# A change to a kernel

A Trainium2 kernel in Tile for eight cores. Each change is traced through the code before it is run; then its result is given, and at the end why.

## The inputs

From the reference program:

~~~python
D_MODEL = 1024
BATCH = 1
SEQ = 256
DEPTH = 2
GRID_W = 64
CTX_LEN = 256
D_FF = 2816
FFN_RES = 0.5
N_MOD = 9
EPS = 1e-6
CONV_CH = 512
CONV_GROUPS = 8
CONV_WIDTH = 31
NA_HEADS = 8
NA_HEAD_DIM = 64
NA_WIDTH = NA_HEADS * NA_HEAD_DIM
NA_WIN_R = 8
NA_WIN_C = 16
EVEN_IN = 2 * CONV_CH + 3 * NA_WIDTH
MIX_WIDTH = CONV_CH + NA_WIDTH
SC_WIDTH = D_MODEL
SC_CONV = 3
N_EVEN = (DEPTH + 1) // 2
N_ODD = DEPTH // 2
kernel_name = "hybrid_conformer_natten_shortconv_dit"
_first_inputs = setup_float32
_narrow_inputs = setup_float32
~~~

The reference program's inputs, by name, type and shape, before any split over the cores:

~~~text
x: bfloat16 [1, 256, 1024]
c: bfloat16 [1, 1024]
ctx: bfloat16 [1, 256, 1024]
c_ctx: bfloat16 [1024]
w_mod: bfloat16 [2, 1024, 9216]
b_mod: bfloat16 [2, 9216]
norm_g: bfloat16 [2, 6, 1024]
ff1_w_gu: bfloat16 [2, 1024, 5632]
ff1_w_down: bfloat16 [2, 2816, 1024]
ff2_w_gu: bfloat16 [2, 1024, 5632]
ff2_w_down: bfloat16 [2, 2816, 1024]
ev_w_in: bfloat16 [1, 1024, 2560]
ev_w_out: bfloat16 [1, 1024, 1024]
ev_dw_w: bfloat16 [1, 31, 512]
ev_dw_b: bfloat16 [1, 512]
ev_ln_g: bfloat16 [1, 512]
ev_ln_b: bfloat16 [1, 512]
ev_rpb: bfloat16 [1, 8, 15, 31]
od_w_in: bfloat16 [1, 1024, 3072]
od_conv_w: bfloat16 [1, 3, 1024]
od_w_out: bfloat16 [1, 1024, 1024]
~~~

## The kernel

This version passes the check below. Parts that the changes do not touch are left out, as marked.

~~~python
import numpy as np
import ml_dtypes
from concourse import mybir
import concourse.bass as bass
RG = [list(range(8))]
BF = mybir.dt.bfloat16
F32 = mybir.dt.float32
I32 = mybir.dt.int32
ALU = mybir.AluOpType
ACTF = mybir.ActivationFunctionType
AX = mybir.AxisListType
EPS = 1e-6
ALL8 = ("core_a", "core_b", "hbm")
MAGIC = 1597374464.0
C2, C1, C0 = 0.38859636, -1.278046, 1.88943646
RK1, RK2 = C1 / C2, C0 / C2
MS = (128, 128, 96)
def input_shard_spec():
    return {
        "ff1_w_down": (None, ALL8, None),
        "ff2_w_down": (None, ALL8, None),
        "ev_dw_w": (None, None, ALL8),
        "ev_dw_b": (None, ALL8),
        "ev_ln_g": (None, ALL8),
        "ev_ln_b": (None, ALL8),
        "ev_rpb": (None, ALL8, None, None),
        "od_conv_w": (None, None, ALL8),
        "od_w_out": (None, ALL8, None),
    }
def _consts():
# ... lines 31 to 34 left out
    cen = np.tile(np.eye(64, dtype=np.float32) - 1.0 / 64.0, (2, 1))
# ... lines 36 to 50 left out
def kernel(tc, ins, outs):
# ... lines 52 to 55 left out
    with es:
        pool = es.enter_context(tc.sbuf_pool(name="sb", bufs=1))
        rot = es.enter_context(tc.sbuf_pool(name="rot", bufs=2))
        pp = es.enter_context(tc.psum_pool(name="pp", bufs=1))
        dram = es.enter_context(tc.tile_pool(name="dr", bufs=1, space=bass.MemoryType.DRAM))
        pid = nc.sync.partition_id()
        def load(out, in_):
            return nc.sync.dma_start(out=out, in_=in_)
        def mm(out, lhsT, rhs, start, stop):
            nc.tensor.matmul(out, lhsT, rhs, start=start, stop=stop)
        def TT(out, a, b, op):
            nc.vector.tensor_tensor(out, a, b, op=op)
        class Lazy:
            def __init__(self, *a, **k):
                self.a, self.t = (a, k), None
            def __getitem__(self, i):
                if self.t is None:
                    self.t = rot.tile(*self.a[0], **self.a[1])
                return self.t[i]
        DEP = mybir.DependencyInfo(mybir.DependencyClass.Sync, mybir.DependencyReason.DATA)
        todo = []
        ev_w = {}
        LAT = {"PE": 0.19, "DVE": 0.13, "ACT": 0.13, "DMA": 0.3, None: 0.0}
        eng_free = {e: 0.0 for e in LAT}
        slots = {"gu": [0.0] * 3, "dn": [0.0], "Y": [0.0], "S": [0.0], "M": [0.0]}
        procs = []
        cur = [None]
        class Ev:
            def __init__(self, t=None):
                self.t = t
            def set(self):
                self.t = cur[0].done
        class Proc:
            def __init__(self, gen, t, prio):
                self.gen, self.t, self.done, self.prio = gen, t, t, prio
                self.req = (None, 0.0, (), None, False)
        logs = []
        def log(k, what):
            logs.append((round(cur[0].done, 1), k, what))
        def spawn(gen, prio=0.0, t=None):
            procs.append(Proc(gen, t if t is not None else (cur[0].done if cur[0] else 0.0), prio))
        def use(eng, dur, evs=(), need=None, nb=False):
            return (eng, dur, evs, need, nb)
        def wait(*evs):
            return (None, 0.0, evs, None, False)
        def D(n, evs=(), nb=False):
            return ("DVE", 0.069 + 0.00104 * n, evs, None, nb)
        def A(n, evs=(), nb=False):
            return ("ACT", 0.06 + 0.00083 * n, evs, None, nb)
        def PEu(n, evs=(), need=None, nb=False):
            return ("PE", 0.059 * n, evs, need, nb)
        def rel(*names):
            for nm in names:
                slots[nm].append(cur[0].done)
        def run():
            while procs:
                best = None
                for p in procs:
                    eng, dur, evs, need, nb, boost = (p.req + (0.0,))[:6]
                    if any(e.t is None for e in evs) or (need and not slots[need]):
                        continue
                    st = max([p.t, eng_free[eng] if eng else 0.0] + [e.t for e in evs] + ([min(slots[need])] if need else []))
                    key = (st + (p.prio + boost if eng else -1.0), st)
                    if best is None or key < best[0]:
                        best = (key, st, p)
                if best is None or (best[2].prio >= 5 and todo and best[1] > max(q.t for q in procs) + 1.0):
                    assert todo, "planner: nothing can run"
                    issue()
                    continue
                if all(q.prio >= 5 for q in procs):
                    return
                _, st, p = best
                eng, dur, evs, need, nb = p.req[:5]
                if need:
                    slots[need].remove(min(slots[need]))
                if eng:
                    eng_free[eng] = st + dur
                p.done = st + dur + LAT[eng]
                p.t = st if nb else p.done
                cur[0] = p
                try:
                    p.req = next(p.gen)
                except StopIteration:
                    procs.remove(p)
                if eng == "DVE":
                    cur[0] = p
                    tick()
        sp_free = [3.6]
        def issue(ev=None):
            item = todo.pop(0)
            dur, fn = item if isinstance(item, tuple) else (0.05, item)
            ld = fn()
            now = cur[0].done if cur[0] else 0.0
            sp_free[0] = max(sp_free[0], now) + 0.46
            eng_free["DMA"] = max(eng_free["DMA"], sp_free[0] + 0.7) + dur
            if ev is not None:
                tc.add_manual_dep(ld.ins, ev.name, DEP, reason="pace")
            for e, left in list(ev_w.values()):
                if e.t is None and len(todo) <= left[0]:
                    e.t = eng_free["DMA"] + 0.4
        def pump(n, ev=None):
            for _ in range(n):
                if todo and ev is None:
                    issue()
        def tick():
            now = cur[0].done
            if not todo or not ev_w["W12"][0] or eng_free["DMA"] > now + 1.3 or sp_free[0] > now + 0.3:
                return
            for ins in reversed(nc.cur_bb.bb.instructions[-6:]):
                if ins.engine == mybir.EngineType.DVE:
                    issue(ins)
                    return
        def group(nm):
            ev_w[nm] = (Ev(), [len(todo)])
        def need(nm):
            return ev_w[nm][0]
        cvals = _consts().astype(ml_dtypes.bfloat16)
        cdram = nc.inline_tensor(cvals, name="ctab")
        ctab = pool.tile([128, cvals.shape[1] - 256], BF, name="ctab")
        ctb2 = pool.tile([128, 256], BF, name="ctb2")
        cc_row = pool.tile([16, 128], BF, name="cc_row")
        nc.scalar.dma_start(out=cc_row[0:8, :], in_=ins["c"][0, :].rearrange("(t f) -> t f", t=8))
        nc.scalar.dma_start(out=cc_row[8:16, :], in_=ins["c_ctx"][:].rearrange("(t f) -> t f", t=8))
        xt = {}
        tokt = Lazy([128, 2, 2, 1024], BF, name="tok", tag="sh1", bufs=1)
        for i, (nm, src) in enumerate((("x", x_in), ("c", ctx_in))):
            for a in range(2):
                xt[nm, a] = tokt[:, i, a, :]
        for a in range(2):
            nc.scalar.dma_start(out=xt["x", a], in_=x_in[0, a * 128:(a + 1) * 128, :])
        load(ctb2[:], cdram[:, 0:256])
        o = 0
        def cut(n):
            nonlocal o
            a = ctab[:, o:o + n]
            o += n
            return a
        anti, wmask, cen, o64, epsr = [cut(n) for n in (128, 256, 64, 64, 16)]
        ident, ones = ctb2[:, 0:128], ctb2[:, 128:256]
        def wm_tile(l, lo, n, nm, tag):
            t = Lazy([128, 8, n], BF, name=nm, tag=tag, bufs=1)
            b = pool.tile([1, n], BF, name=nm + "b")
            src = ins["w_mod"][l].rearrange("(k p) n -> p k n", p=128)
            def ld(ks):
                return (ks.stop - ks.start) * 128 * n * 2 / 330e3, lambda: load(t[:, ks, :], src[:, ks, bass.ds(pid * n + lo, n)])
            return (t, b), [lambda: load(b[:], ins["b_mod"][l:l + 1, bass.ds(pid * n + lo, n)])], ld
        wm0, ldb, ld = wm_tile(0, 0, 256, "wm0", "wma")
        ld(slice(0, 8))[1]()
        ldb[0]()
        def ffn_w(l, which):
            if (l, which) == (1, 2):
                gu = [Lazy([128, 8, 704], BF, name="gu12", tag="sh1", bufs=1)] * 2
            elif (l, which) == (0, 1):
                gu = [pool.tile([128, 4, 704], BF, name=f"gu01{kh}") for kh in range(2)]
            else:
                gu = [pool.tile([128, 8, 704], BF, name=f"gu{l}{which}")] * 2
            dn = pool.tile([128, 3, 1024], BF, name=f"dn{l}{which}") if (l, which) != (1, 2) else Lazy([128, 3, 1024], BF, name="dn12", tag="sh3", bufs=1)
            src = ins[f"ff{which}_w_gu"][l].rearrange("(k p) n -> p k n", p=128)
            two = gu[0] is not gu[1]
            def G(k, lo, n):
                return gu[k // 4][:, k % 4 if two else k, lo:lo + n]
            for kh in range(2):
                for g in range(2):
                    ks = slice(kh * 4, kh * 4 + 4)
                    kd = slice(0, 4) if two else ks
                    todo.append((1.09, lambda ks=ks, kd=kd, g=g, kh=kh: load(gu[kh][:, kd, g * 352:g * 352 + 352], src[:, ks, bass.ds(pid * 352 + g * 2816, 352)])))
            dsrc = ins[f"ff{which}_w_down"][l]
            for a in range(2):
                todo.append((0.8, lambda a=a: load(dn[:, a, :], dsrc[a * 128:(a + 1) * 128, :])))
            todo.append((0.58, lambda: load(dn[0:96, 2, :], dsrc[256:352, :])))
            return G, dn
        W01 = ffn_w(0, 1)
        gn = pool.tile([96, 128], BF, name="gn")
        load(gn[:], ins["norm_g"].rearrange("l j (t f) -> (l j t) f", f=128))
        pump(1)
        todo.append((0.41, lambda: load(ctab[:], cdram[:, 256:])))
        for a in range(2):
            todo.append((0.8, lambda a=a: load(xt["c", a], ctx_in[0, a * 128:(a + 1) * 128, :])))
        group("ctx")
        wm1, ldb, ld = wm_tile(0, 2048, 384, "wm1", "wma")
        todo += ldb + [ld(slice(4 * i, 4 * i + 4)) for i in range(2)]
        group("wm1")
        own = pool.tile([64, 1024], BF, name="own")
        for i, src in enumerate((x_in, ctx_in)):
            for h in range(2):
                todo.append((0.5, lambda i=i, h=h, src=src: load(own[i * 32 + h * 16:i * 32 + h * 16 + 16, :], src[0, bass.ds(pid * 16 + h * 128, 16), :])))
        group("own")
        small = pool.tile([22, 128], BF, name="small")
        nc.gpsimd.memset(small[:], 0.0)
        nc.gpsimd.dma_start(out=small[0:16, 0:64], in_=ins["ev_dw_w"][0, 0:16, :])
        nc.gpsimd.dma_start(out=small[0:15, 64:128], in_=ins["ev_dw_w"][0, 16:31, :])
        for i, nm in enumerate(("ev_dw_b", "ev_ln_g", "ev_ln_b")):
            nc.gpsimd.dma_start(out=small[16 + i:17 + i, 0:64], in_=ins[nm][:, :])
        nc.gpsimd.dma_start(out=small[19:22, :], in_=ins["od_conv_w"][0, :, :])
        tp = pool.tile([15, 128], BF, name="tp")
        nc.gpsimd.memset(tp[:], 0.0)
        nc.gpsimd.dma_start(out=tp[:, 48:79], in_=ins["ev_rpb"][0, 0, :, :])
        tpd = dram.tile([15, 128], BF, name="tpd")
        todo.append(lambda: load(tpd[:, :], tp[:]))
        evw = Lazy([128, 8, 5, 64], BF, name="evw", tag="sh3", bufs=1)
        esrc = ins["ev_w_in"][0].rearrange("(k p) n -> p k n", p=128)
        for j in range(5):
            todo.append((0.73, lambda j=j: load(evw[:, :, j, :], esrc[:, :, bass.ds(pid * 64 + 512 * j, 64)])))
        brev = [pool.tile([128, 4, 64], BF, name=f"brev{t}") for t in range(2)]
        for r in range(4):
            s = tpd[:, :]
            ap = bass.AP(s.tensor, s.offset + (7 - r) * 128, [[1, 64], [128, 4], [1, 64]])
            todo.append(lambda r=r, ap=ap: load(brev[r // 2][(r % 2) * 64:(r % 2) * 64 + 64, :, :], ap))
        evo = pool.tile([128, 1024], BF, name="evo")
        for j in range(2):
            todo.append(lambda j=j: load(evo[64 * j:64 * j + 64, :], ins["ev_w_out"][0, bass.ds(pid * 64 + 512 * j, 64), :]))
        n_early = len(todo)
        group("ev")
        W02 = ffn_w(0, 2)
        group("W02")
        wm1b, ldb, ld = wm_tile(0, 5120, 512, "wm1b", "wma")
        todo += ldb + [ld(slice(4 * i, 4 * i + 4)) for i in range(2)]
        group("wm1b")
        wm2, ldb, ld = wm_tile(1, 0, 1152, "wm2", "wmd")
        todo += ldb + [ld(slice(i, i + 1)) for i in range(8)]
        group("wm2")
        W11 = ffn_w(1, 1)
        group("W11")
        odw = Lazy([128, 8, 3, 128], BF, name="odw", tag="sh2", bufs=1)
        osrc = ins["od_w_in"][0].rearrange("(k p) n -> p k n", p=128)
        for j in range(3):
            for kh in range(2):
                todo.append((0.73, lambda j=j, kh=kh: load(odw[:, 4 * kh:4 * kh + 4, j, :], osrc[:, 4 * kh:4 * kh + 4, bass.ds(pid * 128 + 1024 * j, 128)])))
        odo = pool.tile([128, 1024], BF, name="odo")
        todo.append((0.8, lambda: load(odo[:], ins["od_w_out"][0, :, :])))
        group("od")
        W12 = ffn_w(1, 2)
        group("W12")
        for e, left in ev_w.values():
            left[0] = len(todo) - left[0]
        def bc_t(v):
            return v.unsqueeze(2).to_broadcast([128, 8, 16])
        def bc_k(r):
            return r.unsqueeze(1).to_broadcast([128, 8, 16])
        def t16(nm, dt=F32, bufs=3):
            return rot.tile([128, 8, 16], dt, name=nm, tag=nm, bufs=bufs)
        def g_rsqrt(src, n, res, parts=128, tag="rs", free=None):
            bufs = 1 if n > 16 else 4
            yield D(n)
            y0 = rot.tile([128, n], I32, name=tag + "y0", tag=tag + "y0", bufs=bufs)
            nc.vector.tensor_scalar(y0[0:parts], src.bitcast(I32), -0.5, MAGIC, op0=ALU.mult, op1=ALU.add)
            yf = y0[0:parts].bitcast(F32)
            t = rot.tile([128, n], F32, name=tag + "t", tag=tag + "t", bufs=bufs)
            yield D(n)
            TT(t[0:parts], yf, yf, ALU.mult)
            yield D(n)
            TT(t[0:parts], t[0:parts], src, ALU.mult)
            if free:
                rel(free)
            yield D(n)
            nc.vector.scalar_tensor_tensor(t[0:parts], t[0:parts], RK1, t[0:parts], op0=ALU.add, op1=ALU.mult)
            out = rot.tile([128, n], F32, name=tag + "o", tag=tag + "o", bufs=bufs)
            yield D(n)
            nc.vector.scalar_tensor_tensor(out[0:parts], t[0:parts], RK2, yf, op0=ALU.add, op1=ALU.mult)
            res.append(out)
        def g_xch(out, in_, pattern, stream, kind, ev=None, n=0, dma=0.73):
            with tc.collective(replica_groups=RG, shared_outs=[out], sems=1, stream=stream) as cc:
                (recv,) = cc.sems
                inc = cc.remote_dma_broadcast_einops(out, in_, remote_sem=recv, **{kind: pattern})
                cc.wait_inc(recv, inc, acquire=[out])
            t0 = cur[0].done
            eng_free["DMA"] = max(eng_free["DMA"], t0 + 0.4) + dma
            yield use(None, eng_free["DMA"] + LAT["DMA"] - t0)
            log(stream, "xch %s trig %.1f" % (kind, t0))
        def g_list(items, ev, res=None):
            for eng, dur, fn in items:
                yield use(eng, dur)
                x = fn()
                if res is not None:
                    res.append(x)
            ev.set()
        def g_mod(wm, n, nm, stream, res, npump, evs=()):
            t, b = wm
            nch = n // 128
            for j in range(nch):
                yield use("PE", 0.35, evs, need="M" if j == 0 else None, nb=True)
                if j == 0:
                    ps = pp.tile([128, nch, 2], F32, name="ps_" + nm, tag="M")
# ... lines 339 to 343 left out
            s = pool.tile([128, nch, 2], F32, name="s_" + nm)
            evi = nc.vector.tensor_copy(s[:], ps[:])
            rel("M")
            ev = pool.tile([128, 8, nch, 2], F32, name="e_" + nm)
            yield from g_xch(ev[:], s[:], "R p n c -> S p R n c", stream, "repeat", evi, npump, 0.1)
            res.append(ev[:].rearrange("p r n c -> p (r n) c").rearrange("p (k t) c -> p k t c", t=8))
        def svec(m1, g, nm):
            v = pool.tile([128, 8], F32, name=nm)
            nc.vector.scalar_tensor_tensor(v[:], m1, 1.0, g, op0=ALU.add, op1=ALU.mult)
            return v
        def avec(m2, g, f, nm):
            v = pool.tile([128, 8], F32, name=nm)
            nc.vector.scalar_tensor_tensor(v[:], m2, f, g, op0=ALU.mult, op1=ALU.mult)
            return v
        def mulvec(x, y, nm):
            v = pool.tile([128, 8], F32, name=nm)
            TT(v[:], x[:], y[:], ALU.mult)
            return v
        def g_down(rhs, lhs, nk, st, n, res, evs0, evs1):
            js = ((0, 1, 2, 3), (4, 5, 6, 7))
            first = True
            for part, evs in (([list(range(nk - 1))] if nk > 1 else []) and [(list(range(nk - 1)), evs0)]) + [([nk - 1], evs1)]:
                yield PEu(8 * len(part), evs, "dn" if first else None)
                if first:
                    ps = [pp.tile([128, len(g), 128], F32, name="dnps", tag="dn", bufs=2) for g in js]
                    first = False
                for g, p in zip(js, ps):
                    for jj, j in enumerate(g):
                        for i in part:
                            mm(p[:, jj, :], lhs(i, j), rhs(i), i == 0 and (jj == 0 or nk == 1), i == nk - 1 and (jj == len(g) - 1 or nk == 1))
            snd = rot.tile([128, 8, 8, 16], BF, name="snd" + st, tag="snd" + st, bufs=2 if st in "AB" else 1)
            def ev(gi, a, b, eng):
                def f():
                    g = js[gi]
                    o = snd[:, :, g[a]:g[b - 1] + 1, :].rearrange("p d j t -> p j d t")
                    i_ = ps[gi][:, a:b, :].rearrange("p j (d t) -> p j d t", t=16)
                    return nc.scalar.copy(o, i_) if eng == "ACT" else nc.vector.tensor_copy(o, i_)
                return (eng, (0.06 + 0.00083 * 128 * (b - a)) if eng == "ACT" else 0.07 + 0.00104 * 128 * (b - a), f)
            log(st, "down mm")
            e1, e2 = Ev(), Ev()
            r1, r2 = [], []
            spawn(g_list([ev(0, 0, 4, "DVE")], e1, r1), -0.1)
            spawn(g_list([ev(1, 0, 4, "ACT")], e2, r2), -0.1)
            yield wait(e1, e2)
            rel("dn")
            rcv = rot.tile([128, 8, 128], BF, name="rcv" + st, tag="rcv" + st, bufs=2 if st in "AB" else 1)
            yield from g_xch(rcv[:], snd[:].rearrange("p d j t -> p d (j t)"), "R p S f -> S p R f", st, "rearrange", r2[-1], n)
            res.append(rcv)
        def g_sumsq(sq, res):
            yield use("PE", 0.23, (), "S") + (-0.6,)
            S = pp.tile([128, 16], F32, name="S", tag="S")[:]
            mm(S, ones, epsr, True, False)
            for k in range(8):
                mm(S, ones, sq[:, k, :], False, k == 7)
            log("chain", "S")
            yield from g_rsqrt(S, 16, res, free="S")
            log("chain", "r")
        def g_square(src, res):
            yield A(128)
            sq = t16("sq", BF)
            log("chain", "sq")
            nc.scalar.activation(sq[:], src, ACTF.Square)
            res.append(sq)
        def g_squareY(Y, res):
            yield D(128)
            sq = t16("sq", BF)
            nc.vector.tensor_tensor(sq[:], Y, Y, op=ALU.mult)
            res.append(sq)
        def newX(key):
            return rot.tile([128, 8, 16], F32, name=f"X{key[0]}{key[1]}", tag=f"X{key[0]}{key[1]}", bufs=2)
        def g_sumY(rcv, res):
            yield use("PE", 0.45, (), "Y") + (-0.6,)
            Y = pp.tile([128, 8, 16], F32, name="Y", tag="Y")
            for s in range(8):
                mm(Y[:].rearrange("p k t -> p (k t)"), ident, rcv[:, s, :], s == 0, s == 7)
            res.append(Y)
            log("chain", "Y")
        def g_post(rcv, key, a):
            r = []
            yield from g_sumY(rcv, r)
            Y = r.pop()[:]
            e1 = Ev()
            Z = t16("Z")
            def gz():
                yield D(128)
                TT(Z[:], Y, bc_t(a[:]), ALU.mult)
                rel("Y")
                e1.set()
# ... lines 432 to 442 left out
        def hv_tile(st):
            return rot.tile([128, 8, 8, 16], BF, name="hv" + st, tag="hv" + st, bufs=2 if st in "AB" else 1)
        def g_post_pre(rcv, key, a, s, m0, st, n, res):
# ... lines 446 to 448 left out
            G = t16("G")
            Xn = X[key]
            def gg():
                yield D(128)
                TT(G[:], Xn[:], bc_t(s[:]), ALU.mult)
                e1.set()
# ... lines 455 to 461 left out
            hs = rot.tile([128, 8, 16], BF, name="hs" + st, tag="hs" + st)
# ... lines 463 to 466 left out
        def g_post_send(rcv, key, a, s, sa, st, n, res, evrx):
            r = []
            Xo = X[key]
            Xs = t16("Xs")
            ex, ez, eZ = Ev(), Ev(), Ev()
            def gx():
                yield D(128)
                TT(Xs[:], Xo[:], bc_t(s[:]), ALU.mult)
                ex.set()
            spawn(gx(), 0.3)
            yield from g_sumY(rcv, r)
            Y = r.pop()[:]
            Zs, Z = t16("Zs"), t16("Z")
            def gz():
                yield D(128)
                TT(Zs[:], Y, bc_t(sa[:]), ALU.mult)
                ez.set()
                yield D(128)
                TT(Z[:], Y, bc_t(a[:]), ALU.mult)
                rel("Y")
                eZ.set()
            yield from g_square(Y, r)
            spawn(gz())
            yield from g_sumsq(r.pop(), r)
            rr = r.pop()
            yield D(128, (ez,))
            TT(Zs[:], Zs[:], bc_k(rr[:]), ALU.mult)
            yield D(128, (ex,))
            hs = rot.tile([128, 8, 16], BF, name="hs" + st, tag="hs" + st)
            evi = nc.vector.tensor_tensor(hs[:], Zs[:], Xs[:], op=ALU.add)
            hv = hv_tile(st)
            def grx():
# ... lines 499 to 502 left out
                TT(Xn[:], Z[:], Xo[:], ALU.add)
                X[key] = Xn
                yield from g_square(Xn[:], r)
                yield from g_sumsq(r.pop(), r)
                r2 = r.pop()
                rx = rot.tile([128, 8, 16], F32, name="rx" + st, tag="rx" + st)
                yield from g_xch(rx[:], r2[:], "R p f -> S p R f", "r" + st, "repeat", None, 0, 0.2)
                rxs[key] = rx[:].rearrange("p r t -> p (r t)")
                evrx.set()
            spawn(grx())
            yield from g_xch(hv[:].rearrange("p r k t -> p r (k t)"), hs[:].rearrange("p k t -> p (k t)"), "R p f -> S p R f", st, "repeat", evi, n)
            res.append(hv)
        rxs = {}
        def g_ffn(rhs, W, st, n, res, key=None, bias=None, evrx=(), dn_ev=()):
            G, dn = W
            hid = rot.tile([128, 3, 128], BF, name="hid", tag="hid", bufs=3)
            evs = [Ev(), Ev(), Ev()]
            def g_hid(ps, i):
                M = MS[i]
                sg = rot.tile([128, 128], F32, name="sg", tag="sg", bufs=3)
                if bias is None:
                    yield A(128)
                    nc.scalar.activation(sg[0:M], ps[0:M, 0, :], ACTF.Silu)
                    yield D(128)
                    evh = nc.vector.tensor_tensor(hid[0:M, i, :], sg[0:M], ps[0:M, 1, :], op=ALU.mult)
                    rel("gu")
                else:
                    tg = rot.tile([128, 2, 128], F32, name="tg", tag="tg", bufs=3)
                    yield D(256, evrx)
                    TT(tg[0:M], ps[0:M], rxs[key].unsqueeze(1).to_broadcast([128, 2, 128])[0:M], ALU.mult)
                    rel("gu")
                    yield A(280, tuple(bias[1:]))
                    nc.scalar.activation(sg[0:M], tg[0:M, 0, :], ACTF.Silu, bias=bias[0][0][0:M, i:i + 1])
                    yield D(190)
                    nc.vector.scalar_tensor_tensor(hid[0:M, i, :], tg[0:M, 1, :], bias[0][0][0:M, 3 + i:4 + i], sg[0:M], op0=ALU.add, op1=ALU.mult)
                evs[i].set()
            for i in range(3):
                M = MS[i]
                for g in range(2):
                    yield PEu(8, (), "gu" if g == 0 else None, nb=True)
                    if g == 0:
                        ps = pp.tile([128, 2, 128], F32, name="gups", tag="gu", bufs=3)
                    for k in range(8):
                        mm(ps[0:M, g, :], G(k, g * 352 + i * 128, M), rhs(k), k == 0, k == 7)
                spawn(g_hid(ps, i))
            yield from g_down(lambda i: hid[0:MS[i], i, :], lambda i, j: dn[0:MS[i], i, j * 128:(j + 1) * 128], 3, st, n, res, (evs[0], evs[1]) + tuple(dn_ev), (evs[2],))
        def g_bias(m0, lhs, ms, nm, box, ev, evs=(), t=0.0):
            nn = len(ms)
            yield D(8, evs)
            mb = pool.tile([128, 8], BF, name="mb_" + nm)
            nc.vector.tensor_copy(mb[:], m0())
            for i, M in enumerate(ms):
                yield use("PE", 0.22, (), "M" if i == 0 else None, nb=True)
                if i == 0:
                    ps = pp.tile([128, nn], F32, name="psb_" + nm, tag="M")
                for k in range(8):
                    mm(ps[0:M, i:i + 1], lhs(k, i), mb[:, k:k + 1], k == 0, k == 7)
            yield use(None, 0.4)
            yield A(nn)
            out = pool.tile([128, nn], F32, name="bc_" + nm)
            if 96 in ms:
                for a in (0, 3):
                    nc.scalar.copy(out[:, a:a + 2], ps[:, a:a + 2])
                    nc.scalar.copy(out[0:96, a + 2:a + 3], ps[0:96, a + 2:a + 3])
            else:
                nc.scalar.copy(out[:], ps[:])
            rel("M")
            box.append(out)
            ev.set()
        def ffn_lhs(W):
            return lambda k, i: W[0](k, (i // 3) * 352 + (i % 3) * 128, MS[i % 3])
        X, M = {}, {}
        V = {}
# ... lines 576 to 581 left out
        sc = pool.tile([128, 2, 8], BF, name="sc")
        gT = pool.tile([128, 12, 8], F32, name="gT")
        ev_sc = Ev()
        h0t = Lazy([128, 2, 8, 256], BF, name="h0", tag="sh2", bufs=1)
        ST = {("x", 0): "A", ("x", 1): "B", ("c", 0): "C", ("c", 1): "D"}
        ymix = pool.tile([128, 256], BF, name="ymix")
        ev_y = {0: Ev(), 1: Ev()}
        kk = pool.tile([64, 512], BF, name="kk")
        qq = pool.tile([64, 256], BF, name="qq")
        vv = pool.tile([128, 4, 64], BF, name="vv")
        xg = pool.tile([128, 288], BF, name="xg")
        nc.gpsimd.memset(xg[:], 0.0)
        cx = pool.tile([128, 258], BF, name="cx")
        nc.gpsimd.memset(cx[:], 0.0)
        ev_cx = {0: Ev(), 1: Ev()}
        cw = pool.tile([128, 16, 64], BF, name="cw")
        cb = pool.tile([64, 1], F32, name="cb")
        gsc = pool.tile([64, 1], F32, name="gsc")
        lnv = pool.tile([64, 3], F32, name="lnv")
        ocd = pool.tile([128, 3, 128], BF, name="ocd")
        def p_mod0():
            yield use("ACT", 1.3)
            wu = pool.tile([128, 1], F32, name="wu")
# ... lines 605 to 608 left out
            ps = pp.tile([128, 16], BF, name="ps_c", tag="M")
# ... lines 610 to 623 left out
        def p_gT():
            yield use("PE", 0.1, (), "M")
            psg = pp.tile([128, 96], BF, name="ps_g", tag="M")
            nc.tensor.transpose(psg[:], gn[:], ident[0:96, 0:96])
            yield D(96)
            nc.vector.tensor_scalar(gT[:].rearrange("p j t -> p (j t)"), psg[:], 32.0 * C2, None, op0=ALU.mult)
            rel("M")
            ev_gT.set()
        def p_own():
            yield use("PE", 0.5, (need("own"),), "M")
            pso = pp.tile([128, 8, 64], BF, name="ps_own", tag="M")
            for k in range(8):
                nc.tensor.transpose(pso[:, k, :], own[:, k * 128:(k + 1) * 128], ident[0:64, 0:64])
            for i, nm in enumerate("xc"):
                for h in range(2):
                    yield D(128)
                    X[nm, h] = newX((nm, h))
                    nc.vector.tensor_copy(X[nm, h][:], pso[:, :, i * 32 + h * 16:i * 32 + h * 16 + 16])
            rel("M")
            ev_own.set()
        def p_mod1():
            r = []
            yield wait(ev_own)
            yield from g_mod(wm1, 384, "m1", "mod", r, 1, (need("wm1"),))
            m1 = r[0]
            yield D(250)
            for ci, nm in enumerate("xc"):
                V["a0" + nm] = avec(m1[:, 0, :, ci], gT[:, 1, :], 0.5, "a0" + nm)
                V["s1" + nm] = svec(m1[:, 2, :, ci], gT[:, 2, :], "s1" + nm)
                V["m01" + nm] = m1[:, 1, :, ci]
            ev_m1.set()
            yield use(None, 0.0, (Ev(30.0),))
            r = []
            yield from g_mod(wm1b, 512, "m1b", "mod", r, 1, (need("wm1b"),))
            mb = r[0]
            V["m02"] = mb[:, 1, :, 0]
            yield D(8)
            V["a1"] = avec(mb[:, 0, :, 0], gT[:, 3, :], 1.0, "a1")
            yield D(8)
            V["s2"] = svec(mb[:, 2, :, 0], gT[:, 4, :], "s2")
            yield D(8)
            V["sa1"] = mulvec(V["a1"], V["s2"], "sa1")
            yield D(8)
            V["a2"] = avec(mb[:, 3, :, 0], gT[:, 5, :], 0.5, "a2")
            ev_m1b.set()
            yield wait(need("W02"))
            yield from g_bias(lambda: V["m02"], ffn_lhs(W02), MS + MS, "f02", box["02"], ev_b["02"])
        def p_mod2():
            yield use(None, 0.0, (Ev(50.0), ev_y[0]))
            r = []
            yield from g_mod(wm2, 1152, "m2", "mod", r, 1, (need("wm2"),))
            m2 = r[0]
            for k3 in range(3):
                yield D(8)
                V["ls", k3] = svec(m2[:, 3 * k3 + 1, :, 0], gT[:, 6 + 2 * k3, :], f"ls{k3}")
                if k3 == 0:
                    yield D(8)
                    V["sa2"] = mulvec(V["a2"], V["ls", 0], "sa2")
                    ev_m2.set()
                else:
                    yield D(8)
                    V["sa3" if k3 == 1 else "sa4"] = mulvec(V["la", k3 - 1], V["ls", k3], f"sa{k3 + 2}")
                yield D(8)
                V["la", k3] = avec(m2[:, 3 * k3 + 2, :, 0], gT[:, 7 + 2 * k3, :], 1.0 if k3 == 1 else 0.5, f"la{k3}")
                V["lm", k3] = m2[:, 3 * k3, :, 0]
            ev_m2b.set()
            yield wait(need("W11"))
            yield from g_bias(lambda: V["lm", 0], ffn_lhs(W11), MS + MS, "f11", box["11"], ev_b["11"])
            yield use(None, 6.0)
            yield wait(need("od"))
            yield from g_bias(lambda: V["lm", 1], lambda k, i: odw[:, k, i, :], (128, 128, 128), "od", box["od"], ev_b["od"])
            yield use(None, 6.0)
            yield wait(need("W12"))
            yield from g_bias(lambda: V["lm", 2], ffn_lhs(W12), MS + MS, "f12", box["12"], ev_b["12"])
        def p_consts():
            yield use("PE", 0.1, (need("ev"),), "M")
            psw = pp.tile([128, 22], BF, name="ps_w", tag="M")
            nc.tensor.transpose(psw[:], small[:], ident[0:22, 0:22])
            wT = pool.tile([128, 22], F32, name="wT")
            lnb16 = pool.tile([64, 1], BF, name="lnb16")
            yield D(16)
            nc.vector.tensor_copy(wT[:], psw[:])
            nc.vector.tensor_copy(lnb16[:], psw[0:64, 16:17])
            nc.vector.tensor_scalar(gsc[:], psw[0:64, 17:18], C2, None, op0=ALU.mult)
            nc.vector.tensor_copy(lnv[:], psw[0:64, 16:19])
            rel("M")
            for j in range(16):
                nc.gpsimd.tensor_scalar(cw[:, j, :], cen, wT[:, j:j + 1], None, op0=ALU.mult)
            yield use("PE", 0.05, (), "M")
            psb = pp.tile([64, 1], F32, name="ps_b", tag="M")
            mm(psb[:], cen[0:64, :], lnb16[:], True, True)
            yield D(1)
            nc.vector.tensor_copy(cb[:], psb[:])
            rel("M")
            for t in range(2):
                nc.gpsimd.tensor_tensor(brev[t][:].rearrange("p r w -> p (r w)"), brev[t][:].rearrange("p r w -> p (r w)"), wmask, op=ALU.add)
            for j in range(3):
                nc.gpsimd.tensor_scalar(ocd[:, j, :], ident, wT[:, 19 + j:20 + j], None, op0=ALU.mult)
            ev_cc.set()
        def p_first(key):
# ... lines 724 to 726 left out
            ss = pool.tile([128, 1], F32, name=f"ss_{nm}{a}")
            junk = rot.tile([128, 1024], BF, name="junk", tag="big")
# ... lines 729 to 732 left out
            r = []
            yield from g_rsqrt(ss[:], 1, r, tag="rs0")
            yield D(320)
            nc.vector.tensor_scalar(t, t, r[0][:], None, op0=ALU.mult)
            slot = "gu" if nm == "x" else "M"
            phs = []
            if nm == "x":
                for g in range(2):
                    yield use("PE", 0.43, (), slot) + (-0.4,)
                    ph = pp.tile([128, 4, 128], BF, name="ph", tag=slot, bufs=3)
                    phs.append(ph)
                    for k in range(4):
                        nc.tensor.transpose(ph[:, k, :], t[:, (4 * g + k) * 128:(4 * g + k + 1) * 128], ident)
            else:
                yield use("PE", 0.5, (), slot) + (-0.4,)
                ph = pp.tile([128, 8, 128], BF, name="ph", tag=slot)
                phs = [ph[:, 0:4, :], ph[:, 4:8, :]]
# ... lines 750 to 755 left out
            def fa(k):
                return ("ACT", 0.35, lambda: nc.scalar.activation(h[:, k, a * 128:(a + 1) * 128], phs[k // 4][:, k % 4, :], ACTF.Identity, bias=m0[:, k:k + 1], scale=s0[:, k:k + 1]))
            def fd(k):
                return ("DVE", 0.25, lambda: nc.vector.tensor_scalar(h[:, k, a * 128:(a + 1) * 128], phs[0][:, k, :], s0[:, k:k + 1], m0[:, k:k + 1], op0=ALU.mult, op1=ALU.add))
            if nm == "x":
                spawn(g_list([fa(k) for k in range(4, 8)], e1))
                spawn(g_list([fd(k) for k in range(4)], e2))
                yield wait(e1, e2)
                rel("gu", "gu")
            else:
                spawn(g_list([fa(k) for k in range(8)], e1))
                yield wait(e1)
                rel("M")
        def p_conv():
            yield use("PE", 1.75, (ev_glu[0], ev_glu[1], ev_cc), "gu")
            cvp = pp.tile([64, 256], F32, name="cvp", tag="gu", bufs=3)
            for j in range(16):
                mm(cvp[:], cw[:, j, :], xg[:, j:j + 256], j == 0, j == 15)
            d2 = pool.tile([64, 256], BF, name="d2")
            yield A(256, nb=True)
            nc.scalar.activation(d2[:], cvp[:], ACTF.Square, bias=cb[:])
            dd = pool.tile([64, 256], F32, name="dd")
            yield D(256)
            nc.vector.tensor_scalar(dd[:], cvp[:], cb[:], None, op0=ALU.add)
            rel("gu")
            yield PEu(2, (), "gu")
            vp = pp.tile([64, 256], F32, name="vp", tag="gu", bufs=3)
            mm(vp[:], o64[0:64, :], d2[:], True, True)
            vs = pool.tile([64, 256], F32, name="vs")
            yield D(256)
            nc.vector.tensor_scalar(vs[:], vp[:], EPS, None, op0=ALU.add)
            rel("gu")
            r = []
            yield from g_rsqrt(vs[:], 256, r, parts=64, tag="rsc")
            yield D(256)
            TT(dd[:], dd[:], r[0][0:64], ALU.mult)
            yield A(256)
            nc.scalar.activation(ymix[0:64, :], dd[:], ACTF.Silu, bias=lnv[:, 2:3], scale=gsc[:])
            ev_conv.set()
        def p_half(key):
# ... lines 796 to 807 left out
            hc = rot.tile([128, 8, 8, 16], BF, name="hc", tag="big")
            ehc = Ev()
            spawn(g_list([("DVE", 0.6, lambda: nc.vector.tensor_copy(hc[:].rearrange("p k r t -> p r k t"), hv[:]))], ehc), 0.0)
            if lat:
                yield PEu(8, (), "gu")
                psa = pp.tile([128, 128], F32, name="evpa", tag="gu", bufs=3)
                for k in range(8):
                    mm(psa[:], evw[:, k, 0:2, :].rearrange("p a b -> p (a b)"), hv[:, :, k, :], k == 0, k == 7)
                def gglu():
                    yield A(128)
                    sgt = rot.tile([64, 128], F32, name="sgt", tag="sgt")
                    nc.scalar.activation(sgt[:], psa[64:128, :], ACTF.Tanh, scale=0.5)
                    yield D(128)
                    glu = rot.tile([64, 128], F32, name="glu", tag="glu")
# ... lines 822 to 831 left out
                ps = pp.tile([128, 2, 128], F32, name="evps", tag="gu", bufs=3)
# ... lines 833 to 838 left out
            else:
                yield PEu(8, (), "gu")
                ps = pp.tile([128, 2, 128], F32, name="evps", tag="gu", bufs=3)
# ... lines 842 to 856 left out
            Sp = pp.tile([128, 512], F32, name="Sp", tag="gu", bufs=3)
# ... lines 858 to 860 left out
            nm_ = rot.tile([128, 1], F32, name="nmax", tag="nmax")
            nc.vector.tensor_reduce(nm_[:], Sp[:], axis=AX.X, op=ALU.max, negate=True)
            yield A(512)
            P = rot.tile([128, 512], BF, name="P", tag="P")
            den = rot.tile([128, 1], F32, name="den", tag="den")
# ... lines 866 to 868 left out
            rd = rot.tile([128, 1], F32, name="rd", tag="rd")
            nc.vector.reciprocal(rd[:], den[:])
            yield D(64)
            dg = rot.tile([128, 128], BF, name="dg", tag="dg")
            nc.vector.tensor_scalar(dg[:], ident, rd[:], None, op0=ALU.mult)
            yield PEu(4, (), "dn")
            PTs = [pp.tile([128, 2, 128], F32, name="PT", tag="dn", bufs=2) for _ in range(2)]
            for kt in range(4):
                mm(PTs[kt // 2][:, kt % 2, :], P[:, kt * 128:(kt + 1) * 128], dg[:], True, True)
            pt = rot.tile([128, 4, 128], BF, name="pt", tag="pt")
            e1, e2 = Ev(), Ev()
            spawn(g_list([("ACT", 0.28, lambda: nc.scalar.copy(pt[:, 0:2, :], PTs[0][:]))], e1))
            spawn(g_list([("DVE", 0.33, lambda: nc.vector.tensor_copy(pt[:, 2:4, :], PTs[1][:]))], e2))
            yield PEu(4, (e1, e2), "gu")
            rel("dn")
            yb = pp.tile([128, 128], F32, name="yb", tag="gu", bufs=3)
# ... lines 885 to 906 left out
            ps = pp.tile([128, 3, 128], F32, name="odps", tag="gu", bufs=3)
# ... lines 908 to 912 left out
            tg = rot.tile([128, 2, 128], F32, name="tg", tag="tg", bufs=3)
# ... lines 914 to 918 left out
            cs = rot.tile([128, 128], F32, name="cs", tag="cs")
# ... lines 920 to 924 left out
            bg = rot.tile([128, 128], F32, name="bg", tag="bg")
# ... lines 926 to 928 left out
            cp = pp.tile([128, 128], F32, name="cp", tag="gu", bufs=3)
# ... lines 930 to 932 left out
            ym2 = rot.tile([128, 128], BF, name="ym2", tag="ym2")
# ... lines 934 to 944 left out
            fs = rot.tile([128, 8, 16], BF, name="hs" + st, tag="hs" + st)
# ... lines 946 to 948 left out
            po = [pp.tile([16, 4, 128], BF, name="po", tag="dn", bufs=2) for _ in range(2)]
            for k in range(8):
                nc.tensor.transpose(po[k // 4][:, k % 4, :], fs[:, k, :], ident)
            xo = rot.tile([16, 8, 128], BF, name="xo", tag="xo")
            e1, e2 = Ev(), Ev()
            spawn(g_list([("ACT", 0.5, lambda: nc.scalar.copy(xo[:, 0:4, :], po[0][:]))], e1))
            spawn(g_list([("DVE", 0.5, lambda: nc.vector.tensor_copy(xo[:, 4:8, :], po[1][:]))], e2))
            yield wait(e1, e2)
            rel("dn")
            fo = rot.tile([128, 1024], BF, name="fo", tag="big")
            yield from g_xch(fo[:], xo[:].rearrange("t k p -> t (k p)"), "R t f -> S (R t) f", st, "repeat")
            nc.sync.dma_start(out=outs[0][0, h * 128:(h + 1) * 128, :], in_=fo[:])
        def p_warm():
            while True:
                yield use("PE", 0.14, (), "M") + (-9.75,)
                junk = pp.tile([128, 256], F32, name="junkp", tag="M")
                mm(junk[:], ident, ctb2[:], True, True)
                rel("M")
        with tc.manual_schedule(engines={mybir.EngineType.PE, mybir.EngineType.DVE, mybir.EngineType.Activation}):
            spawn(p_mod0(), -0.4, 1.0)
            spawn(p_half(("x", 0)), 0.0, 3.3)
            spawn(p_half(("x", 1)), 0.02, 5.6)
            spawn(p_gT(), 0.0, 5.6)
            spawn(p_half(("c", 0)), 0.04, 13.5)
            spawn(p_half(("c", 1)), 0.06, 14.0)
            spawn(p_own(), -0.3, 18.0)
            spawn(p_mod1(), -0.3, 18.0)
            spawn(p_consts(), -0.2, 22.0)
            spawn(p_conv(), 0.1)
            spawn(p_mod2(), 0.2)
            spawn(p_warm(), 10.0, 8.0)
            run()
        print("PLAN", max(eng_free.values()), {k: round(v.t, 1) for k, v in (("m0", ev_m0), ("m1", ev_m1), ("m1b", ev_m1b), ("m2", ev_m2), ("kvA", ev_kv["x", 0]), ("kvD", ev_kv["c", 1]), ("conv", ev_conv), ("y0", ev_y[0]), ("cx0", ev_cx[0]), ("cx1", ev_cx[1]))}, len(todo), " | ".join(map(str, sorted(logs))))
~~~

## The check

Each version is built for the chip and then run in the instruction-level simulator with its race detector on. The run must end, and the outputs must be finite and agree with the reference within bounds. A version can fail by a data race, a semaphore race, a deadlock, NaN or inf, wrong values, a read of memory that it has not written, or a refusal by the build. The simulator fills memory that was never written with NaN and refuses most reads of bytes that still belong to an earlier tile. Tile gives a tile its slot at its first write; tiles of one tag take their slots in the order in which the code first writes them, while other ready work may be reordered; a deadlock over slots is found when the kernel is built. The race detector takes semaphore waits and drains, with what follows from them, as order. Queue order serves between TensorE's matmuls and transposes, except in the row-tile case below; on another engine it does not order a compute instruction's write after an earlier compute instruction's read, whatever the distance. It also counts as data races, when nothing orders them, two engines on one PSUM bank and 32-partition quadrant, reads included; two matmuls from different row tiles of one tiling mode into one bank and quadrant; and two Pool instructions in which different Q7 cores both read or both write the same 16 partitions, the cores being counted from each operand's start partition. A wait on an engine's compute instruction covers its earlier compute instructions. Most reads of SBUF or PSUM bytes last written under another tensor's name are refused, padding included.

## Change 1, to the kernel above

~~~diff
--- before.py
+++ after.py
@@ -77,7 +77,7 @@
         ev_w = {}
         LAT = {"PE": 0.19, "DVE": 0.13, "ACT": 0.13, "DMA": 0.3, None: 0.0}
         eng_free = {e: 0.0 for e in LAT}
-        slots = {"gu": [0.0] * 3, "dn": [0.0], "Y": [0.0], "S": [0.0], "M": [0.0]}
+        slots = {"gu": [0.0] * 3, "dn": [0.0], "Y": [0.0], "S": [0.0], "tg": [0.0] * 3, "M": [0.0]}
         procs = []
         cur = [None]
         class Ev:
@@ -108,6 +108,7 @@
             for nm in names:
                 slots[nm].append(cur[0].done)
         def run():
+            idle = 0
             while procs:
                 best = None
                 for p in procs:
@@ -118,13 +119,16 @@
                     key = (st + (p.prio + boost if eng else -1.0), st)
                     if best is None or key < best[0]:
                         best = (key, st, p)
-                if best is None or (best[2].prio >= 5 and todo and best[1] > max(q.t for q in procs) + 1.0):
+                idle = idle + 1 if best is not None and best[2].prio >= 5 else 0
+                if best is None or idle > 30:
                     assert todo, "planner: nothing can run"
                     issue()
+                    idle = 0
                     continue
                 if all(q.prio >= 5 for q in procs):
                     return
                 _, st, p = best
+                tick(st)
                 eng, dur, evs, need, nb = p.req[:5]
                 if need:
                     slots[need].remove(min(slots[need]))
@@ -137,15 +141,14 @@
                     p.req = next(p.gen)
                 except StopIteration:
                     procs.remove(p)
-                if eng == "DVE":
-                    cur[0] = p
-                    tick()
         sp_free = [3.6]
-        def issue(ev=None):
+        hold = [0]
+        def issue(ev=None, now=None):
             item = todo.pop(0)
             dur, fn = item if isinstance(item, tuple) else (0.05, item)
             ld = fn()
-            now = cur[0].done if cur[0] else 0.0
+            if now is None:
+                now = cur[0].done if cur[0] else 0.0
             sp_free[0] = max(sp_free[0], now) + 0.46
             eng_free["DMA"] = max(eng_free["DMA"], sp_free[0] + 0.7) + dur
             if ev is not None:
@@ -157,14 +160,14 @@
             for _ in range(n):
                 if todo and ev is None:
                     issue()
-        def tick():
-            now = cur[0].done
-            if not todo or not ev_w["W12"][0] or eng_free["DMA"] > now + 1.3 or sp_free[0] > now + 0.3:
-                return
-            for ins in reversed(nc.cur_bb.bb.instructions[-6:]):
-                if ins.engine == mybir.EngineType.DVE:
-                    issue(ins)
+        def tick(st):
+            while todo and not hold[0] and eng_free["DMA"] < st + 0.9 and sp_free[0] < st + 0.2:
+                for ins in reversed(nc.cur_bb.bb.instructions[-60:]):
+                    if ins.engine == mybir.EngineType.DVE:
+                        break
+                else:
                     return
+                issue(ins, st)
         def group(nm):
             ev_w[nm] = (Ev(), [len(todo)])
         def need(nm):
@@ -228,18 +231,18 @@
         gn = pool.tile([96, 128], BF, name="gn")
         load(gn[:], ins["norm_g"].rearrange("l j (t f) -> (l j t) f", f=128))
         pump(1)
-        todo.append((0.41, lambda: load(ctab[:], cdram[:, 256:])))
+        wm1, ldb, ld = wm_tile(0, 2048, 384, "wm1", "wma")
+        todo += ldb + [ld(slice(4 * i, 4 * i + 4)) for i in range(2)]
+        group("wm1")
         for a in range(2):
             todo.append((0.8, lambda a=a: load(xt["c", a], ctx_in[0, a * 128:(a + 1) * 128, :])))
         group("ctx")
-        wm1, ldb, ld = wm_tile(0, 2048, 384, "wm1", "wma")
-        todo += ldb + [ld(slice(4 * i, 4 * i + 4)) for i in range(2)]
-        group("wm1")
         own = pool.tile([64, 1024], BF, name="own")
         for i, src in enumerate((x_in, ctx_in)):
             for h in range(2):
                 todo.append((0.5, lambda i=i, h=h, src=src: load(own[i * 32 + h * 16:i * 32 + h * 16 + 16, :], src[0, bass.ds(pid * 16 + h * 128, 16), :])))
         group("own")
+        todo.append((0.41, lambda: load(ctab[:], cdram[:, 256:])))
         small = pool.tile([22, 128], BF, name="small")
         nc.gpsimd.memset(small[:], 0.0)
         nc.gpsimd.dma_start(out=small[0:16, 0:64], in_=ins["ev_dw_w"][0, 0:16, :])
@@ -266,11 +269,11 @@
             todo.append(lambda j=j: load(evo[64 * j:64 * j + 64, :], ins["ev_w_out"][0, bass.ds(pid * 64 + 512 * j, 64), :]))
         n_early = len(todo)
         group("ev")
-        W02 = ffn_w(0, 2)
-        group("W02")
         wm1b, ldb, ld = wm_tile(0, 5120, 512, "wm1b", "wma")
         todo += ldb + [ld(slice(4 * i, 4 * i + 4)) for i in range(2)]
         group("wm1b")
+        W02 = ffn_w(0, 2)
+        group("W02")
         wm2, ldb, ld = wm_tile(1, 0, 1152, "wm2", "wmd")
         todo += ldb + [ld(slice(i, i + 1)) for i in range(8)]
         group("wm2")
@@ -294,7 +297,9 @@
             return r.unsqueeze(1).to_broadcast([128, 8, 16])
         def t16(nm, dt=F32, bufs=3):
             return rot.tile([128, 8, 16], dt, name=nm, tag=nm, bufs=bufs)
-        def g_rsqrt(src, n, res, parts=128, tag="rs", free=None):
+        def g_rsqrt(src, n, res, parts=128, tag="rs", free=None, boost=0.0):
+            def D(n):
+                return ("DVE", 0.069 + 0.00104 * n, (), None, False, boost)
             bufs = 1 if n > 16 else 4
             yield D(n)
             y0 = rot.tile([128, n], I32, name=tag + "y0", tag=tag + "y0", bufs=bufs)
@@ -380,6 +385,7 @@
                     return nc.scalar.copy(o, i_) if eng == "ACT" else nc.vector.tensor_copy(o, i_)
                 return (eng, (0.06 + 0.00083 * 128 * (b - a)) if eng == "ACT" else 0.07 + 0.00104 * 128 * (b - a), f)
             log(st, "down mm")
+            hold[0] += 1
             e1, e2 = Ev(), Ev()
             r1, r2 = [], []
             spawn(g_list([ev(0, 0, 4, "DVE")], e1, r1), -0.1)
@@ -387,16 +393,19 @@
             yield wait(e1, e2)
             rel("dn")
             rcv = rot.tile([128, 8, 128], BF, name="rcv" + st, tag="rcv" + st, bufs=2 if st in "AB" else 1)
+            hold[0] -= 1
             yield from g_xch(rcv[:], snd[:].rearrange("p d j t -> p d (j t)"), "R p S f -> S p R f", st, "rearrange", r2[-1], n)
             res.append(rcv)
-        def g_sumsq(sq, res):
+        def g_sumsq(sq, res, crit=True):
             yield use("PE", 0.23, (), "S") + (-0.6,)
             S = pp.tile([128, 16], F32, name="S", tag="S")[:]
             mm(S, ones, epsr, True, False)
             for k in range(8):
                 mm(S, ones, sq[:, k, :], False, k == 7)
             log("chain", "S")
-            yield from g_rsqrt(S, 16, res, free="S")
+            hold[0] += crit
+            yield from g_rsqrt(S, 16, res, free="S", boost=-0.3 if crit else 0.0)
+            hold[0] -= crit
             log("chain", "r")
         def g_square(src, res):
             yield A(128)
@@ -489,9 +498,9 @@
             spawn(gz())
             yield from g_sumsq(r.pop(), r)
             rr = r.pop()
-            yield D(128, (ez,))
+            yield D(128, (ez,)) + (-0.3,)
             TT(Zs[:], Zs[:], bc_k(rr[:]), ALU.mult)
-            yield D(128, (ex,))
+            yield D(128, (ex,)) + (-0.3,)
             hs = rot.tile([128, 8, 16], BF, name="hs" + st, tag="hs" + st)
             evi = nc.vector.tensor_tensor(hs[:], Zs[:], Xs[:], op=ALU.add)
             hv = hv_tile(st)
@@ -503,7 +512,7 @@
                 TT(Xn[:], Z[:], Xo[:], ALU.add)
                 X[key] = Xn
                 yield from g_square(Xn[:], r)
-                yield from g_sumsq(r.pop(), r)
+                yield from g_sumsq(r.pop(), r, False)
                 r2 = r.pop()
                 rx = rot.tile([128, 8, 16], F32, name="rx" + st, tag="rx" + st)
                 yield from g_xch(rx[:], r2[:], "R p f -> S p R f", "r" + st, "repeat", None, 0, 0.2)
@@ -528,13 +537,14 @@
                     rel("gu")
                 else:
                     tg = rot.tile([128, 2, 128], F32, name="tg", tag="tg", bufs=3)
-                    yield D(256, evrx)
+                    yield D(256, tuple(evrx) + tuple(bias[1:]))[:3] + ("tg", False)
                     TT(tg[0:M], ps[0:M], rxs[key].unsqueeze(1).to_broadcast([128, 2, 128])[0:M], ALU.mult)
                     rel("gu")
                     yield A(280, tuple(bias[1:]))
                     nc.scalar.activation(sg[0:M], tg[0:M, 0, :], ACTF.Silu, bias=bias[0][0][0:M, i:i + 1])
                     yield D(190)
                     nc.vector.scalar_tensor_tensor(hid[0:M, i, :], tg[0:M, 1, :], bias[0][0][0:M, 3 + i:4 + i], sg[0:M], op0=ALU.add, op1=ALU.mult)
+                    rel("tg")
                 evs[i].set()
             for i in range(3):
                 M = MS[i]
@@ -666,6 +676,7 @@
             yield D(8)
             V["a2"] = avec(mb[:, 3, :, 0], gT[:, 5, :], 0.5, "a2")
             ev_m1b.set()
+            cur[0].prio = -0.05
             yield wait(need("W02"))
             yield from g_bias(lambda: V["m02"], ffn_lhs(W02), MS + MS, "f02", box["02"], ev_b["02"])
         def p_mod2():
@@ -734,7 +745,7 @@
             yield from g_rsqrt(ss[:], 1, r, tag="rs0")
             yield D(320)
             nc.vector.tensor_scalar(t, t, r[0][:], None, op0=ALU.mult)
-            slot = "gu" if nm == "x" else "M"
+            slot = "gu" if nm == "x" else "YS"[a]
             phs = []
             if nm == "x":
                 for g in range(2):
@@ -765,7 +776,7 @@
             else:
                 spawn(g_list([fa(k) for k in range(8)], e1))
                 yield wait(e1)
-                rel("M")
+                rel(slot)
         def p_conv():
             yield use("PE", 1.75, (ev_glu[0], ev_glu[1], ev_cc), "gu")
             cvp = pp.tile([64, 256], F32, name="cvp", tag="gu", bufs=3)
@@ -975,7 +986,7 @@
             spawn(p_mod1(), -0.3, 18.0)
             spawn(p_consts(), -0.2, 22.0)
             spawn(p_conv(), 0.1)
-            spawn(p_mod2(), 0.2)
+            spawn(p_mod2(), 0.0)
             spawn(p_warm(), 10.0, 8.0)
             run()
         print("PLAN", max(eng_free.values()), {k: round(v.t, 1) for k, v in (("m0", ev_m0), ("m1", ev_m1), ("m1b", ev_m1b), ("m2", ev_m2), ("kvA", ev_kv["x", 0]), ("kvD", ev_kv["c", 1]), ("conv", ev_conv), ("y0", ev_y[0]), ("cx0", ev_cx[0]), ("cx1", ev_cx[1]))}, len(todo), " | ".join(map(str, sorted(logs))))
~~~

### Trace

1. Hunks in order.
- `slots` gains `"tg": [0.0] * 3`, a planner count for the SBUF tag `tg` (bufs=3).
- `run` gains `idle`. The forced issue now depends on `idle > 30`, and `tick(st)` is called before each step.
- `issue` takes `now`. `hold` is new. `tick` loops, and looks 60 instructions back for a DVE instruction.
- Load order: `wm1` goes before `ctx`, `ctab` after `own`, `wm1b` before `W02`.
- `g_rsqrt` gets a local `D` and a boost.
- `g_down` and `g_sumsq` raise and lower `hold`. `g_post_send` steps get boosts, and `grx` passes `crit=False`.
- `g_hid` waits for the bias and a `tg` slot before its multiply.
- `p_mod1` changes its own prio, and `p_mod2` is spawned at 0.0.
- `p_first` for `c` takes PSUM tag `"YS"[a]` in place of `M`.

2. Are the request tuples well formed? `run` reads `(p.req + (0.0,))[:6]` and later `p.req[:5]`. The local `D` yields six entries, `(…, False, boost)`. `D(128, (ez,)) + (-0.3,)` also gives six. `D(256, …)[:3] + ("tg", False)` gives five, with `need="tg"`. All unpack. `hold` is assigned before `run()` is called, and `hold[0] += crit` adds a bool to an int.

3. Can `idle > 30` trip `assert todo` when the list is empty? `p_warm` costs 0.14 plus latency 0.19 per trip, so 31 trips in a row are about 10 us with no other process step. The printed gaps include exchanges of one to three us, `use(None, 6.0)` and the wait for `Ev(30.0)` in `p_mod1`. The long wait is `Ev(50.0)` in `p_mod2`. Summing load durations on the planner's DMA clock, `wm1b` ends past 27, `W02` past 34, `wm2` past 41, `W11` past 48, `od` past 53 and `W12` past 60, so `todo` is not empty while that wait lasts. After that the streams and biases step often enough. No trip is visible; the exact plan depends partly on omitted lines.

4. Can `hold` stay raised and starve a load that a process needs? In `g_down` it spans `yield wait(e1, e2)`, whose two lists are one DVE and one ACT copy with no other condition. In `g_sumsq` it spans five DVE steps without events. Both always fall back. Even while raised, `best is None` or `idle > 30` still issues.

5. Does a load's manual dependency close a cycle? `issue(ins, st)` ties the load to a DVE instruction already in the block. That instruction precedes the load in the code and cannot need data from it. When no DVE instruction lies in the last 60, the `else: return` leaves issuing to the idle path.

6. `ctab` formerly came before `group("ctx")`; now it follows `group("own")`, so `need("own")` no longer covers it. Could `epsr` be read before the load is emitted? The first printed reader is `mm(S, ones, epsr, True, False)` in `g_sumsq`. A post receives `a`, made from `V["a0x"]`, and that exists only after `p_mod1` has passed `yield wait(ev_own)`, the 384-column matmuls and an exchange. `ctab` is the very next item after the four `own` loads. `own`'s event time is `eng_free["DMA"] + 0.4`, so at a step starting then `eng_free["DMA"] < st + 0.9` holds unless an exchange or `hold` delays it. Several steps and microseconds remain, including warm-up trips. `cen`, `wmask` and `o64` are reached through `p_consts`, which needs `ev`, a later group. The early read is not forced, and by the times it does not occur.

7. Tag `wma`, bufs=1, holds `wm0`, `wm1` and `wm1b` in that order, before and after. `wm1` is now issued right after `W01`. Three remaining `gu` loads and three `dn` loads put it past planner time 10.5, after `p_mod0` (started at 1.0) should have used `wm0`. `wm1b` is issued only after the `own`, `ctab` and `ev` loads; `wm1` is read when `own` is in. Even if a load were emitted before the earlier tile's reads, those reads need only `wm1`, `sc` and PSUM, nothing of `wm1b`, so a blocked load would wait and be released.

8. The other shared slots: `odw` over `h0`, `dn12` over `evw`, `gu12` over `tok`. Their relative order is unchanged, and they are issued past planner time 48, after the opening streams by the times. Their readers do not wait on the later tile.

9. PSUM: `"YS"[0]` is `Y` and `"YS"[1]` is `S`. `ph` is 8·128·2 = 2048 bytes, one bank. As the Trainium skill's PSUM page states, there are eight 2 KiB banks; the tags take gu 3, dn 2, Y 1, S 1, M 1, eight in all. The tile keeps default bufs=1, and its planner slot is returned by `rel(slot)` after `wait(e1)`. Only ACT reads it. The next `Y` or `S` group starts with `start=True`, which clears the bits over its bank and quadrants, so the transposes leave nothing to accumulate on. Holding `Y` or `S` while ACT copies only delays a chain; those copies need no `Y` or `S` themselves.

10. Does `need="tg"` create a planner cycle? `g_hid` now keeps `gu` until `bias[1:]` is set. The producer `g_bias` uses slot `M`, DVE, PE, ACT and the loads, not `gu` or `tg`. `rel("tg")` follows the last read, `scalar_tensor_tensor`. The `bias is None` branch never takes the slot and never returns it. Balanced.

11. The real `tg` ring has three slots, and the odd process allocates `tg` without the planner count. If three FFN multiplies bunch while an odd tile still has unissued readers, DVE's fixed order could wait on itself. Bunching is plausible: three multiplies start 0.335 apart, while the first closing operation is ready at about 0.89. But the odd tile itself must get a `gu` bank and then run about 1.4 us of matmuls, and the count now caps FFN tiles at three, where formerly multiplies could run ahead of a late bias without limit. The odd readers are among the omitted lines. The risk is reduced, not removed.

12. Boosted and deferred `g_rsqrt` calls: `S` is one slot, released by `rel(free)` after the third operation, so few calls overlap against bufs=4. `sq` has three buffers; when `c` holds `S`, only the two `x` streams are near a sum. No order across fewer buffers is broken in the printed code.

13. Weighing: arithmetic and exchange contents are unchanged, and Tile orders the moved accesses. The remaining dangers are a slot deadlock from the new plan (`tg`, step 11) and the later `ctab`. The riskiest new access is `epsr` in `g_sumsq`; nothing forces the order, but by the times `yield wait(ev_own)` in `p_mod1` together with `ctab` standing next in `todo` covers it. The forecast is a pass, with deadlock as the likeliest alternative.

Verdict before the run: it passes the check (chance of passing: 69 in 100).

### Result

The version passed the check.

## Why change 1 passed

A near version deadlocked:

~~~text
concourse.bass_interp.DeadlockException: Deadlock detected!
Tile tg_2398 (needed by I-2410, InstTensorTensor from kernel.py::67) is waiting for a slot of tag 'tg' (without tag= or offset=, a tile's tag is its name) of pool 'rot' (bufs=3); all of that tag's slots are held by tg_2278, tg_2306, tg_2354.
If the tiles on a line above must be live at the same time, raise bufs= for their tag or give some of them another tag.
Core 0, ins I-2411, InstDMACopy from kernel.py::63 deadlocked waiting for instruction I-2410, InstTensorTensor from kernel.py::67 to complete in instruction I-2411
[cut]
~~~

From that version to this one (the hunks that bear on the fault; 8 others are left out):

~~~diff
--- before.py
+++ after.py
@@ -78,5 +78,5 @@
         LAT = {"PE": 0.19, "DVE": 0.13, "ACT": 0.13, "DMA": 0.3, None: 0.0}
         eng_free = {e: 0.0 for e in LAT}
-        slots = {"gu": [0.0] * 3, "dn": [0.0], "Y": [0.0], "S": [0.0], "M": [0.0]}
+        slots = {"gu": [0.0] * 3, "dn": [0.0], "Y": [0.0], "S": [0.0], "tg": [0.0] * 3, "M": [0.0]}
         procs = []
         cur = [None]
@@ -539,5 +538,5 @@
                 else:
                     tg = rot.tile([128, 2, 128], F32, name="tg", tag="tg", bufs=3)
-                    yield D(256, evrx)
+                    yield D(256, tuple(evrx) + tuple(bias[1:]))[:3] + ("tg", False)
                     TT(tg[0:M], ps[0:M], rxs[key].unsqueeze(1).to_broadcast([128, 2, 128])[0:M], ALU.mult)
                     rel("gu")
@@ -546,4 +545,5 @@
                     yield D(190)
                     nc.vector.scalar_tensor_tensor(hid[0:M, i, :], tg[0:M, 1, :], bias[0][0][0:M, 3 + i:4 + i], sg[0:M], op0=ALU.add, op1=ALU.mult)
+                    rel("tg")
                 evs[i].set()
             for i in range(3):
~~~

The easiest place to break is the rotating tag `tg`, with `bufs=3`. The rule comes from the code and the message: `manual_schedule` fixes DVE's order. If the planner emits a fourth `tg` multiply before the last reader of any of the three live tiles, that multiply waits for a slot which only an instruction behind it can free.

The near version asked only `yield D(256, evrx)`, so nothing counted the three tiles. Its multiplies could also be emitted before the bias that their ACT reader waits for. The message matches: `tg_2398`, first written by the tensor-tensor I-2410, finds every slot held by `tg_2278`, `tg_2306` and `tg_2354`. The load I-2411 waits for I-2410, likely through its pacing edge, so it is a follower. The message does not say which of the four tiles belong to `g_hid` and which to the odd block, nor which holder's reader stands behind I-2410; likely it is a `scalar_tensor_tensor` into `hid`.

This version gives `slots` `"tg": [0.0] * 3`, takes one with `+ ("tg", False)` only when `bias[1:]` is set, and calls `rel("tg")` after that last reader. A fourth FFN multiply is therefore emitted only after a return. The odd block's `tg` stays uncounted; the pass clears it for this plan only. The other hunks also move the plan; their share alone was not run.

On a chip. No chip run of this version is shown, and a pass in the simulator leaves that open.

The trace in hindsight. The forecast was right. Steps 10 and 11 decided it: the count is balanced and caps FFN tiles at three.

Step 11 is false in "without limit": each `g_ffn` call spawns three `g_hid` and then `g_down` waits on `evs`, so the bound was three per call.

Its times recount: 0.335 per multiply, 0.888 to the first closing operation, 1.416 for 24 matmul units.

Step 6 rested on left-out callers of `g_post` and did not treat `anti`. Step 11 rested on left-out odd readers, and step 12's claim on `x` streams was a guess. Step 5 weighed data only, not slot waits.

The pass settles, for this plan, the late `ctab`, the idle assert in step 3 and the odd tile.

To carry over. When a planner fixes an engine's order and its edit shifts timing, check, for each rotating tag, that no tile beyond its `bufs` is first written before at least one of the live tiles has had its last reader; counting the tag from first write to last reader, and taking no tile before an event its reader needs, is one way.
